# A change to a kernel

A Trainium2 kernel in raw Bass. Each change is traced through the code before it is run; then its result is given, and at the end why.

## The inputs

From the reference program:

~~~python
D_MODEL = 1024
BATCH = 1
SEQ = 1024
DEPTH = 1
D_MIX = D_MODEL
D_POOL = D_MIX // 2
POOL_WINDOWS = (2, 4, 8, 16)
N_POOL_GROUPS = len(POOL_WINDOWS)
POOL_GROUP = D_POOL // N_POOL_GROUPS
HEAD_DIM = 64
D_ATTN = D_MIX - D_POOL
N_HEADS = D_ATTN // HEAD_DIM
N_KV_HEADS = 2
GQA_GROUP = N_HEADS // N_KV_HEADS
D_KV = N_KV_HEADS * HEAD_DIM
WINDOW = 128
BLOCK = 128
IN_WIDTHS = (D_POOL, D_POOL, D_ATTN, D_KV, D_KV, D_ATTN)
D_IN = sum(IN_WIDTHS)
EPS = 1e-6
NEG_INF = -1e30
CHUNK = 64
Q_BLOCK = 128
H_FOX = 8
H_CHK = 8
W_FOX = H_FOX * HEAD_DIM
W_CHK = H_CHK * HEAD_DIM
LEFT_CHUNKS = 8
MAX_REL = 128
N_REL = 2 * MAX_REL + 1
N_BRANCH = 2
D_FF = 4 * D_MODEL
NEG = -1e30
N_IN = 3 * W_FOX + H_FOX + 3 * W_CHK + N_BRANCH * D_MODEL
SPLITS = tuple(np.cumsum([W_FOX, W_FOX, W_FOX, H_FOX, W_CHK, W_CHK, W_CHK]).tolist())
_drawn_inputs = setup_inputs
def setup_inputs(seed=0):
    out = dict(first_inputs(seed))
    for name, value in second_inputs(seed + 1).items():
        if name != "x":
            out[name + "_2"] = value
    return out
def setup_inputs(seed=0):
    import zlib
    import numpy as np
    out = dict(_drawn_inputs(seed))
    spreads = {}
    factors = {'attn_sinks': 5.432,
     'norm1_2': 8.0,
     'rel_bias_2': 3.264,
     'norm2_2': 3.597,
     'final_norm_2': 2.673}
    for name, (base, spread) in spreads.items():
        noise = np.random.default_rng([zlib.crc32(name.encode()), seed]).standard_normal(out[name].shape)
        drawn = base * np.exp(spread * noise) if base else spread * noise
        out[name] = __import__('jax').numpy.asarray(drawn.astype(out[name].dtype))
    for name, factor in factors.items():
        out[name] = (out[name] * factor).astype(out[name].dtype)
    return out
~~~

## The kernel

This version passes the check below. Parts that the changes do not touch are left out, as marked.

~~~python
import concourse.bass as bass
from concourse import mybir
from contextlib import ExitStack
F32 = mybir.dt.float32
F32R = mybir.dt.float32r
ALU = mybir.AluOpType
ACT = mybir.ActivationFunctionType
EPS = 1e-6
NEG = -1e30
BIG = 3.0e38
H = 512
ROUNDS = 6
# ... lines 13 to 21 left out
def dve_shared(n):
    return Shared(75 + 1.04 * n)
# ... lines 24 to 40 left out
    def raised(self, name, *what, by=1):
        if name not in self.sems:
            self.sems[name] = self.scope.enter_context(self.nc.semaphore(name))
        self.count[name] = self.count.get(name, 0) + by
        self.value[(name,) + what] = (name, self.count[name])
        return (name if self.counting else self.sems[name]), by
    def landed(self, name, *what):
        return self.raised(name, *what, by=16)
    def also(self, new, *old):
        if self.counting:
            self.other[new] = old
    def at(self, *what):
        while what in self.other:
            what = self.other[what]
        if self.counting:
            return what, 0
        name, value = self.value[what]
        return self.sems[name], value
# ... lines 59 to 62 left out
        self.engine, self.seen = engine, {}
    def wait_ge(self, sem, value):
        if self.seen.get(sem.name, 0) < value:
            self.engine.wait_ge(sem, value)
            self.seen[sem.name] = value
# ... lines 68 to 71 left out
        self.after, self.raises = [], []
    def wait_ge(self, what, value):
        self.after.append(what)
    def then_inc(self, name, by):
        self.raises.append(name)
        return self
# ... lines 78 to 86 left out
        for engine, program in programs.items():
# ... lines 88 to 140 left out
        at = [0] * len(self.streams)
# ... lines 142 to 194 left out
    at, before, last = {}, {}, {}
    for i, x in enumerate(labels):
        at[x] = (first + i) % n
        before[x] = last.get(at[x])
        last[at[x]] = x
    return at, before
def two_block_kernel(nc, xt, w1, wo1, w2, wfa, wba, wbb, wo2, wup, wdn, poolw, vec, alibi, relb,
# ... lines 202 to 211 left out
    with ExitStack() as scope:
# ... lines 213 to 277 left out
        ms_t = sb(scope, "ms_t", [128, 8])
        rs_t = sb(scope, "rs_t", [128, 8])
        Hh, Hl, xa, C, y, xb, xe, acc, hb, rsb = (
# ... lines 281 to 297 left out
        both = (0, 1)
        psum = {}
        for n in ("S0", "S1", "T0", "T1", "PV", "D0", "D1", "D2"):
            psum[n] = scope.enter_context(nc.psum_tensor(n, [128, H], F32))
        S, PV = (psum["S0"], psum["S1"]), psum["PV"]
        def cols(half):
            return slice(half * H, half * H + H)
        def quarter(q):
            return slice(q * H // 2, q * H // 2 + H // 2)
# ... lines 307 to 314 left out
        bank, before, tenant = {}, {}, {}
# ... lines 316 to 644 left out
        raised, landed, also, at = book.raised, book.landed, book.also, book.at
# ... lines 646 to 663 left out
        HB_AT, hb_before = homes(2, [("x", half, k) for half in both for k in range(1, 8)])
# ... lines 665 to 669 left out
        HB_AT.update(more_at)
        hb_before.update(more_before)
        HB = [("x3", 0, k) for k in range(1, 8)] + [("x3", 1, 0, k) for k in range(1, 8)]
        HB += [("x3", 1, 1, k) for k in range(1, 8)]
        more_at, more_before = homes(4, HB)
        HB_AT.update(more_at)
# ... lines 676 to 688 left out
        ga_slots = {"B11": slots["B11"], "B21": slots["B21"], "B22": slots["B22"]}
        for name, (half, j) in OA_PLACE.items():
            ga_slots[name] = (Gh[:, int(name[1]) - 1], Gl[:, half, 4 * j:4 * j + 4, :])
        UP_ROWS = {"B11": (0, 0), "B21": (0, 4), "B22": (1, 4)}
        fill_place = {label: s for label, s, _ in FILLS}
        spare_high, spare_low = (x.rearrange("p (j k) h -> p j (k h)", j=2) for x in slots[spare])
        last_at = [(Wh[:, i, :], Wl[:, i, :]) for i in last_whole]
# ... lines 696 to 703 stand in the diff
        def k2_ready(w, pr, half):
            for h in both:
                w.wait_ge(*at("dma_k%d%d%d" % (pr % 2, half, h), pr))
        def first_attention_over(w):
            for qt in (2, 3):
                w.wait_ge(*at("dve_o", "p1", qt, 7))
        def gates_over(w):
# ... lines 711 to 738 left out
        def hb_free(w, x):
# ... lines 740 to 742 left out
            w.wait_ge(*at("added", *x))
        def raw_free(w, x):
# ... lines 745 to 747 left out
            if x == ("n", "x2"):
                for half in both:
                    w.wait_ge(*at("pe_norm", "sums", "x2", half))
# ... lines 751 to 852 left out
        def sum_free(w, pair, n):
            p = {1: 5, 2: 6, 3: 7, 4: 3}[n]
            older = older_sum.get((pair, n))
            if older is None:
                if pair[0] == "pba":
                    bias_free(w, 16 + pair[1] % 2)
                elif pair[0] == "pga":
                    w.wait_ge(*at("pe_norm", "sums", "x1", 1))
                    w.wait_ge(*at("added", "x1", 1, 7))
                else:
                    for half in both:
                        w.wait_ge(*at("added", "x2", half, 7))
# ... lines 865 to 878 left out
        def tensor(e, w):
            def free_bank(x):
                if before[x] is not None:
                    w.wait_ge(*at("clear", *before[x]))
            def product(x, ks, high, low, operand_high, operand_low, ready, cost=227, out=None, begin=True, parts=(0, 1, 2)):
                free_bank(x)
                into = psum[bank[x]][:, :] if out is None else out
# ... lines 886 to 1072 left out
            def norm_sums(gen, half, cs, into, at_col=0, source=None):
                b0, b1 = cs.start // 128, cs.stop // 128
                source = acc[:, half, cs] if source is None else source
                for b in range(b0, b1):
                    m = e.matmul(into[:, at_col + b:at_col + b + 1], source[:, (b - b0) * 128:(b - b0 + 1) * 128],
                                 ones, start=True, stop=True)
                return m
            def norm_spread(half, cs, into):
                for b in range(cs.start // 128, cs.stop // 128):
                    m = e.transpose(into[:, b * 128:b * 128 + 128],
                                    rs_t[:, half * 4 + b:half * 4 + b + 1].broadcast_to([128, 128]), ident)
                return m
            def norms():
                every = slice(0, H)
                for gen, half in (("x", 0), ("x", 1), ("y", 0), ("x1", 0), ("y", 1), ("x1", 1), ("fg", None), ("x2", 0),
                                  ("x2", 1), ("x3", 0)):
# ... lines 1089 to 1091 left out
                    w.wait_ge(*at("squares_added", gen, half))
                    w.wait_ge(*at("ld_cst"))
                    free_bank(("n", gen, half))
                    norm_sums(gen, half, every, PV).then_inc(*raised("pe_norm", "sums", gen, half))
                    yield 4 * 112 + 350
                    w.wait_ge(*at("pool_norm", gen, half))
                    norm_spread(half, every, PV).then_inc(*raised("pe_norm", "spread", gen, half))
                    yield 4 * 109
                for q in both:
                    x, into = ("x3", 1, q), psum["T1" if q == 0 else "T0"]
                    b = (quarter(q).stop - quarter(q).start) // 128
                    w.wait_ge(*at("squares_added", *x))
                    w.wait_ge(*at("clear", *tenant["T1" if q == 0 else "T0"]))
# ... lines 1105 to 1114 stand in the diff
                    if q == 1:
                        free_bank(("n", "x3", 1))
                        norm_spread(1, quarter(q), PV).then_inc(*raised("pe_norm", "spread", "copy"))
                        yield b * 109
            def forget():
                for half in both:
                    p = 32 * half
                    w.wait_ge(*at("act_squares", ("fg", half)))
                    if half == 0:
                        free_bank(("fg",))
                    for b in range(4):
                        m = e.transpose(PV[:, (half * 4 + b) * 16:(half * 4 + b) * 16 + 16],
                                        fT[half][:, b * 128:b * 128 + 128], cst[p:p + 16, p:p + 16])
                    m.then_inc(*raised("pe_norm", "forget", half))
# ... lines 1129 to 1131 left out
                w.wait_ge(*at("act_squares", "fat"))
                w.wait_ge(*at("ld_triu"))
                e.matmul(PV[:, 0:64], triu[:, :], L2, start=True, stop=True)
                e.matmul(PV[:, 64:128], ones.broadcast_to([128, 128]), L2, start=True, stop=True).then_inc(*raised("pe_norm", "cumulated"))
                yield 900
                w.wait_ge(*at("dve_forget", "cq"))
                e.transpose(PV[0:64, 128:256], cq[:, :, :].rearrange("p h b -> p (h b)"), ident).then_inc(
                    *raised("pe_norm", "cq"))
                yield 109
            def scores():
                for qt, b in ROWS1:
# ... lines 1143 to 1148 left out
                    free_bank(x)
# ... lines 1150 to 1201 left out
            def values():
                for i, (qt, b) in enumerate(ROWS1):
# ... lines 1204 to 1209 left out
                    for kb, part in todo:
                        m = e.matmul(PV[:, 0:256], Vs[:, qt // 2, b - 1 + kb, :], PTa[:, i % 2, part, kb * 256:kb * 256 + 256],
# ... lines 1212 to 1214 left out
                for hd, j in UNITS:
                    pr, hh = hd // 2, hd % 2
                    groups = GROUPS2[hd, j]
                    for g, lay in enumerate(groups):
                        w.wait_ge(*at("dve_pt", "t2", hd, j, g))
                        if g == 0:
                            free_bank(("p2", hd, j))
# ... lines 1222 to 1225 left out
                        for i, (kb, qs, o) in enumerate(lay):
                            for part in (0, 1):
                                m = e.matmul(PV[:, qs[0] * 128:qs[-1] * 128 + 128], V2[pr % 2][:, hh, kb, :],
# ... lines 1229 to 1240 left out
            return {"pe_norm": (0, 0, norms()), "pe_pv": (1, 400, values()), "pe_tr": (2, 400, turned()),
                    "pe_qk": (3, 400, scores()), "pe_dense": (4, 0, dense()), "pe_warm": (9, 0, warm())}
        def vector(e, w):
            every = slice(0, H)
            def add_squares(gen, half, k, cs=every, name="dve_squares"):
                x = gen + (k,)
                w.wait_ge(*at("act_squares", *x))
                w.wait_ge(*at("added", *gen, k - 1))
                if gen == ("x", 1) and k > 2:
                    w.wait_ge(*at("pool_norm", "x", 0))
                also(("added",) + x, name, *x)
                e.tensor_tensor(acc[:, half, cs], acc[:, half, cs], hb[:, HB_AT[x], cs], ALU.add).then_inc(
                    *raised(name, *x))
            def squares():
                order = [("x", 0), ("x", 1), ("y", 0), ("x1", 0), ("y", 1), ("x1", 1), ("x2", 0), ("x2", 1), ("x3", 0)]
                for gen in order:
                    also(("added",) + gen + (0,), "act_squares", *gen, 0)
                    also(("squares_added",) + gen, "added", *gen, 7)
# ... lines 1259 to 1266 stand in the diff
                e.tensor_scalar(ms_t[:, half * 4 + b0:half * 4 + b1], into[:, b0:b1], 1.0 / 1024, EPS, ALU.mult, ALU.add
                                ).then_inc(*raised("dve_norm", "mean", *x))
            def norms():
                w.wait_ge(*at("ld_vec"))
                e.tensor_scalar(sm[:, 0:8], vc[:, SINK:SINK + 8], -1.0, None, ALU.mult).then_inc(*raised("dve_norm", "sinks"))
                yield dve(8)
                w.wait_ge(*at("ld_vec"))
                e.tensor_scalar(sm[:, 8:12], vc[:, PSC:PSC + 4], 0.5, None, ALU.mult).then_inc(*raised("dve_norm", "scales"))
                yield dve(4)
                for half in both:
                    mean(("x", half), half, every, PV)
                    yield 100
                for half in both:
                    mean(("y", half), half, every, PV)
                    yield 100
                    for k in range(8):
                        w.wait_ge(*at("pe_norm", "spread", "y", half))
                        w.wait_ge(*at("clear", "y", half, k))
                        e.scalar_tensor_tensor(y[:, half, k, :], y[:, half, k, :], vc[:, G_POST + k:G_POST + k + 1], PV[:, :],
                                               ALU.mult, ALU.mult).then_inc(*raised("dve_norm", "y", half, k))
                        yield dve(H) + 50
                    also(("clear", "n", "y", half), "dve_norm", "y", half, 7)
                    mean(("x1", half), half, every, PV)
                    yield 100
                    for k in range(8):
                        w.wait_ge(*at("pe_norm", "spread", "x1", half))
                        w.wait_ge(*at("x1_spilled", half, k // 2))
                        e.scalar_tensor_tensor(xb[:, half, k, :], xb[:, half, k, :],
                                               vc[:, G_N1 + k:G_N1 + k + 1], PV[:, :], ALU.mult, ALU.mult).then_inc(
                            *raised("dve_norm", "h1", half, k))
                        yield dve(H) + 50
                    also(("clear", "n", "x1", half), "dve_norm", "h1", half, 7)
                for half in both:
                    mean(("x2", half), half, every, PV)
                    yield 100
                    for k in range(8) if half == 0 else (0, 4, 1, 5, 2, 6, 3, 7):
                        xk = xe[:, half, k, :]
                        w.wait_ge(*at("pe_norm", "spread", "x2", half))
                        w.wait_ge(*at("x2_spilled", half, k))
                        e.scalar_tensor_tensor(xk, xk, vc[:, G_N2 + k:G_N2 + k + 1], PV[:, :], ALU.mult, ALU.mult).then_inc(
                            *raised("dve_norm", "h2", half, k))
                        yield dve(H) + 50
                    also(("clear", "n", "x2", half), "dve_norm", "h2", half, 7)
                mean(("x3", 0), 0, every, PV)
# ... lines 1311 to 1323 stand in the diff
                        if i % 3 != 1:
                            w.wait_ge(*at("hi", "c", half, k))
                            also(("lo", "c", half, k), "dve_norm_lo", "c", half, k)
                            e.tensor_tensor(Hl[:, half, k, :], C[:, half, k, :], Hh[:, half, k, :].bitcast(F32),
                                            ALU.subtract).then_inc(*raised("dve_norm_lo", "c", half, k))
                            yield dve_shared(H)
                for half in both:
                    for k in range(8):
# ... lines 1332 to 1335 left out
                        yield dve_shared(H)
                for half, k in MIXED:
                    w.wait_ge(*at("hi", "m", half, k))
                    also(("lo", "m", half, k), "dve_norm_lo", "m", half, k)
                    e.scalar_tensor_tensor(Ml[:, half, k, :], gbv(k, half), 0.5, Mh[:, half, k, :].bitcast(F32),
                                           ALU.mult, ALU.subtract).then_inc(*raised("dve_norm_lo", "m", half, k))
                    yield dve_shared(H)
                for half in both:
                    for k in range(8) if half == 0 else (0, 4, 1, 5, 2, 6, 3, 7):
# ... lines 1345 to 1348 left out
                        yield dve_shared(H)
            def input_lows(half):
                for k in range(8):
# ... lines 1352 to 1355 left out
                    e.scalar_tensor_tensor(Hl[:, half, k, :], xa[:, half, k, :], vc[:, G_PRE + k:G_PRE + k + 1],
                                           Hh[:, half, k, :].bitcast(F32), ALU.mult, ALU.subtract).then_inc(
                        *raised("dve_x%d" % half, k))
                    yield dve_shared(H)
            def residuals():
                for half in both:
                    for k in range(8):
                        w.wait_ge(*at("dve_norm", "y", half, k))
                        w.wait_ge(*at("ld_xb", half, k // 2))
                        e.tensor_tensor(xb[:, half, k, :], xb[:, half, k, :], y[:, half, k, :], ALU.add).then_inc(
                            *raised("dve_residual", half, k))
                        yield dve_shared(H)
            def forget_gate():
                ft, z = fat[:, :, 0:16], fat[:, :, 16:24]
                m_, a_ = fat[:, :, 0:8], fat[:, :, 8:16]
                w.wait_ge(*at("act_squares", "fat"))
                e.tensor_tensor(z, fat[:, :, 0:8], fat[:, :, 8:16], ALU.add).then_inc(*raised("dve_forget", "z"))
                yield Shared(200)
                w.wait_ge(*at("dve_forget", "z"))
                e.tensor_tensor(z, z, vc[:, FB:FB + 8].unsqueeze(1).broadcast_to([128, 8, 8]), ALU.add).then_inc(
# ... lines 1376 to 1383 left out
                w.wait_ge(*at("act_squares", "exp"))
                e.tensor_scalar(a_, a_, 1.0, None, ALU.add).then_inc(*raised("dve_forget", "one"))
                yield Shared(200)
                w.wait_ge(*at("act_squares", "ln"))
# ... lines 1388 to 1390 left out
                for b in range(1, 7):
                    if b == 1:
                        w.wait_ge(*at("act_squares", "totals"))
                    else:
                        w.wait_ge(*at("dve_forget", "total", b - 1))
                    e.tensor_tensor(LL[:, :, b], LL[:, :, b - 1], LL[:, :, b], ALU.add).then_inc(
                        *raised("dve_forget", "total", b))
                    yield Shared(200)
                sums = PV[:, 0:64].rearrange("p (h b) -> p h b", h=8)
                w.wait_ge(*at("dve_forget", "total", 6))
                e.tensor_copy(cq[:, :, 0:1], sums[:, :, 0:1]).then_inc(*raised("dve_forget", "cq0"))
                yield Shared(200)
                w.wait_ge(*at("dve_forget", "total", 6))
                e.tensor_tensor(cq[:, :, 1:8], sums[:, :, 1:8], LL[:, :, 0:7], ALU.add).then_inc(*raised("dve_forget", "cq"))
                yield Shared(200)
            def maxima():
                for i, (qt, b) in enumerate(ROWS1):
# ... lines 1408 to 1411 left out
                    for hh in range(2):
# ... lines 1413 to 1419 left out
                        w.wait_ge(*at("dve_norm", "sinks"))
# ... lines 1421 to 1426 left out
                    e.tensor_tensor(t2c, nm, vc[:, SINK + 2 * qt:SINK + 2 * qt + 2], ALU.add).then_inc(
                        *raised("dve_max", x, "sink"))
                    yield Shared(80)
                for hd, j in UNITS:
                    for qb in (2 * j, 2 * j + 1):
# ... lines 1432 to 1434 left out
                        for c, (a0, a1) in enumerate(row_cuts(hd, qb)):
# ... lines 1436 to 1453 left out
                            e.tensor_tensor_reduce(buf[:, a0:a1], psum[bank[x]][:, 0:a1 - a0], bias[:, a0:a1], -1.0, start,
                                                   ALU.add, ALU.min, nm).then_inc(*raised("dve_max", x))
                            yield dve(a1 - a0) + 80
                            start = nm
            def normalised():
                for i, (qt, b) in enumerate(ROWS1):
# ... lines 1460 to 1463 left out
                    e.tensor_tensor(ls, ls, es, ALU.add).then_inc(*raised("dve_normalise", "sum", qt, b))
# ... lines 1465 to 1469 left out
                    e.tensor_scalar(SPs[:, i % 4, 0, lo:256], SPs[:, i % 4, 0, lo:256], ri[:, 0:1], None, ALU.mult).then_inc(
                        *raised("dve_normalise", "row", qt, b))
                    yield dve2(n)
                for hd, j in UNITS:
                    for qb in (2 * j, 2 * j + 1):
# ... lines 1475 to 1481 left out
                        e.tensor_scalar(buf, buf, ri, None, ALU.mult).then_inc(*raised("dve_normalise", "row2", hd, qb))
# ... lines 1483 to 1504 left out
            def outputs():
# ... lines 1506 to 1517 left out
                for i, (hd, j) in enumerate(UNITS):
# ... lines 1519 to 1521 left out
                    e.tensor_tensor(osb[0:64, i % 2, :], PV[0:64, 0:256], osb[0:64, i % 2, :], ALU.add).then_inc(
                        *raised("dve_o", *x))
                    yield dve(256)
            def evacuated():
                def scaled(x, half):
# ... lines 1527 to 1529 left out
                    e.tensor_tensor(b, b, rsb[:, half, :], ALU.mult).then_inc(*raised("dve_evac", "scaled", x))
                def query_lows(x, Q, cs):
                    b = projected_rows(x)
                    for h in range(2):
# ... lines 1534 to 1536 left out
                        e.scalar_tensor_tensor(Q(h)[s[0]:s[1], cs], b[r[0]:r[1], :], 0.125,
                                               Q(h)[r[0]:r[1], cs].bitcast(F32), ALU.mult, ALU.subtract).then_inc(
# ... lines 1539 to 1557 left out
                def silu(x, half):
# ... lines 1559 to 1561 left out
                    e.scalar_tensor_tensor(t, t, 1.0, psum[bank[x]][:, :], ALU.add, ALU.mult).then_inc(
                        *raised("dve_evac", x, "silu"))
                    yield dve(H)
                def attention_gate(x, i, half):
# ... lines 1566 to 1570 left out
                    e.scalar_tensor_tensor(ct, ct, 0.5, tg[:, TG_AT[x], :], ALU.mult, ALU.mult).then_inc(
                        *raised("dve_evac", x, "gated"))
                    yield dve_shared(H)
                for x in TOGETHER + EVAC1:
# ... lines 1575 to 1583 left out
                    elif kind == "v":
# ... lines 1585 to 1592 left out
                        e.tensor_tensor(vt[:, :], psum[bank[x]][:, :], rsb[:, half, :], ALU.mult).then_inc(
# ... lines 1594 to 1609 left out
                    else:
# ... lines 1611 to 1614 left out
                        w.wait_ge(*at("dve_norm", "scales"))
# ... lines 1616 to 1618 left out
                        e.scalar_tensor_tensor(C[:, half, g, :], psum[bank[x]][:, :], sm[:, 8 + g:9 + g],
                                               tg[:, TG_AT[t], :], ALU.mult, ALU.mult).then_inc(*raised("dve_evac", x))
# ... lines 1621 to 1747 left out
            def branch_a(n2):
# ... lines 1749 to 1756 left out
                for p, *_ in group[label]:
# ... lines 1758 to 1766 left out
                    elif p in (6, 7):
# ... lines 1768 to 1776 left out
                        e.tensor_tensor(dst, b, p1, ALU.add).then_inc(*raised("dve_evac", x))
                        yield dve(H)
                    elif p == 4:
# ... lines 1780 to 1782 left out
                        e.tensor_tensor(p1, b, p1, ALU.add).then_inc(*raised("dve_evac", x))
# ... lines 1784 to 1786 left out
                    else:
# ... lines 1788 to 1790 left out
                        e.tensor_tensor(dst, b, dst, ALU.add).then_inc(*raised("dve_evac", x))
# ... lines 1792 to 1794 left out
            def up(g):
# ... lines 1796 to 1801 left out
                def square(i):
                    w.wait_ge(*at("dve_evac", label, "sum", i))
                    e.scalar_tensor_tensor(one(i), one(i), 0.0, one(i), ALU.max, ALU.mult).then_inc(
                        *raised("dve_evac", label, "f", i))
                for p, *_ in group[label]:
# ... lines 1807 to 1809 left out
                    elif p == 2:
                        also(("clear",) + x, "dve_evac", label, "f", 0)
                        w.wait_ge(*at("act_evac", x))
                        e.scalar_tensor_tensor(one(0), of(p), 0.0, one(0), ALU.max, ALU.mult).then_inc(
                            *raised("dve_evac", label, "f", 0))
                        yield dve(H)
                    elif p in (6, 7):
# ... lines 1817 to 1827 left out
                        e.tensor_tensor(u2 if p == 6 else u3, of(p), p1, ALU.add).then_inc(*raised("dve_evac", x))
                        yield dve(H)
                        if p == 6 and g == 0:
                            w.wait_ge(*at("dve_evac", x))
                            w.wait_ge(*at("act_evac", label + (3,)))
                            e.tensor_tensor(one(7), one(7), u2, ALU.add).then_inc(*raised("dve_evac", label, "c12"))
                            yield dve_shared(H)
                    elif p == 5:
# ... lines 1836 to 1839 left out
                        e.tensor_tensor(one(2), of(p), u3, ALU.add).then_inc(*raised("dve_evac", label, "sum", 2))
# ... lines 1841 to 1843 left out
                        if g == 0:
                            also(("clear",) + x, "dve_evac", label, "sum", 7)
                            w.wait_ge(*at("dve_evac", label, "c12"))
                            e.tensor_tensor(one(7), of(p), one(7), ALU.add).then_inc(*raised("dve_evac", label, "sum", 7))
# ... lines 1848 to 1850 left out
                    elif p == 4:
# ... lines 1852 to 1854 left out
                        e.tensor_tensor(one(1), of(p), p1, ALU.add).then_inc(*raised("dve_evac", label, "sum", 1))
# ... lines 1856 to 1858 left out
                    else:
# ... lines 1860 to 1863 left out
                        e.tensor_tensor(one(7), of(p), u2, ALU.add).then_inc(*raised("dve_evac", label, "sum", 7))
# ... lines 1865 to 1867 left out
            def plus_x(x, half, n, cs):
# ... lines 1869 to 1872 left out
                e.tensor_tensor(xk, psum[bank[x]][:, 0:cs.stop - cs.start], xk, ALU.add).then_inc(
# ... lines 1874 to 1909 left out
            def branch_operand():
                for k in both:
# ... lines 1912 to 1920 left out
                    for into, a, b, name, was in (((0, 0), (1, 0), (0, 0), "T1", None), ((1, 0), (1, 1), (1, 0), "T3", "T1"),
# ... lines 1922 to 1926 left out
                        e.tensor_tensor(o[into], o[a], o[b], ALU.subtract).then_inc(*raised("dve_sums", name, k))
# ... lines 1928 to 1937 left out
                for k in range(4):
                    x = {(half, j): xe[:, half, k + 4 * j, :] for half in both for j in both}
                    for into, a, b, name, was in (((0, 0), (1, 0), (0, 0), "T1", None), ((1, 0), (1, 1), (1, 0), "T3", "T1"),
# ... lines 1941 to 1943 left out
                        if name == "T1":
                            w.wait_ge(*at("dve_norm", "h2", 1, k))
                        elif name == "T3":
                            w.wait_ge(*at("dve_norm", "h2", 1, k + 4))
                        if was:
                            w.wait_ge(*at("dve_sums", "up", was, k))
                        e.tensor_tensor(x[into], x[a], x[b], ALU.subtract).then_inc(*raised("dve_sums", "up", name, k))
                        yield dve_shared(H)
            def gate_operand():
                for k in range(4):
                    x = {(half, j): xb[:, half, k + 4 * j, :] for half in both for j in both}
                    for into, a, b, name, was in (((0, 0), (1, 0), (0, 0), "T1", None), ((1, 0), (1, 1), (1, 0), "T3", "T1"),
# ... lines 1956 to 1958 left out
                        if name == "T1":
                            w.wait_ge(*at("dve_norm", "h1", 1, k))
                        elif name == "T3":
                            w.wait_ge(*at("dve_norm", "h1", 1, k + 4))
                        if was:
                            w.wait_ge(*at("dve_gsums", was, k))
                        e.tensor_tensor(x[into], x[a], x[b], ALU.subtract).then_inc(*raised("dve_gsums", name, k))
# ... lines 1966 to 1999 left out
            def final():
                def scale(half, k, cs, into, *spread):
                    xk = xe[:, half, k, cs]
                    w.wait_ge(*at("pe_norm", "spread", *spread))
                    e.scalar_tensor_tensor(xk, xk, vc[:, G_FIN + k:G_FIN + k + 1], into[:, cs], ALU.mult, ALU.mult).then_inc(
# ... lines 2005 to 2012 left out
                for k0 in (2, 5):
                    xk = xe[:, 1, k0:k0 + 3, quarter(1)]
                    w.wait_ge(*at("pe_norm", "spread", "x3", 1, 1))
                    w.wait_ge(*at("act_final", k0 + 2))
                    e.tensor_tensor(xk, xk, psum["T0"][:, quarter(1)].unsqueeze(1).broadcast_to([128, 3, H // 2]), ALU.mult
                                    ).then_inc(*raised("dve_final", "x3", 1, 1, k0))
                    yield dve(3 * H // 2)
            streams = {"dve_norm": (0, 0, norms()), "dve_norm_lo": (0, 0, norm_lows()),
# ... lines 2021 to 2031 left out
        def scalar(e, w):
            def squares():
                def square(x, half, k, src, cs, into):
                    i = e.activation(into, src[:, half, k, cs], ACT.Square)
                    i.then_inc(*raised("act_squares", *x))
# ... lines 2037 to 2047 left out
                yield from rows("x3", 0, xe, square)
                for q in both:
                    for n in range(8):
                        x = ("x3", 1, q, n)
                        w.wait_ge(*at("dve_evac", ("d", n, 1, q), 1, n))
                        if n == 0:
                            into = acc[:, 1, quarter(q)]
                            if q == 0:
                                sums_free(w, "x3", 1)
                            else:
                                w.wait_ge(*at("added", "x3", 1, 0, 7))
# ... lines 2059 to 2066 stand in the diff
                if x[0] == "x3":
                    for step in (16, 17):
                        sums_read(w, step)
                hb_free(w, x)
            def sums_read(w, step):
                for pair in dict.fromkeys(pair for *_, pair in group["dn", step]):
                    for p, _, _, _, of in group["dn", step]:
                        if of == pair and p in WEIGHT_SUM:
                            w.wait_ge(*at("w_lo", ("dn", step, p)))
            def sums_free(w, gen, half):
                if gen == "x":
                    return
                if gen == "y":
                    w.wait_ge(*at("pe_norm", "sums", "x", half))
                    first_attention_over(w)
                elif gen == "x1":
                    w.wait_ge(*at("pe_norm", "sums", "y", half))
                elif gen == "x2":
                    w.wait_ge(*at("pe_norm", "sums", "x1", half))
# ... lines 2086 to 2088 left out
            def rows(gen, half, src, square):
                for k in range(8):
# ... lines 2091 to 2105 left out
                    if k == 0:
                        sums_free(w, gen, half)
                        into = acc[:, half, :]
                    else:
                        into = hb[:, HB_AT[x], :]
# ... lines 2111 to 2117 left out
            def forget():
                ft, a_ = fat[:, :, 0:16], fat[:, :, 8:16]
                for half in both:
                    x = ("fg", half)
                    w.wait_ge(*at("dense", *x))
                    w.wait_ge(*at("added", "x1", 1, 7))
                    also(("clear",) + x, "act_squares", x)
                    e.copy(fT[half], psum[bank[x]][0:16, :]).then_inc(*raised("act_squares", x))
                    yield act(H)
                for half in both:
                    w.wait_ge(*at("pe_norm", "forget", half))
                w.wait_ge(*at("added", "x1", 1, 7))
                e.copy(ft, PV[:, 0:128].rearrange("p (b c) -> p b c", b=8)).then_inc(*raised("act_squares", "fat"))
                yield act(128)
                w.wait_ge(*at("dve_forget", "abs"))
                e.activation(a_, a_, ACT.Exp, scale=-1.0).then_inc(*raised("act_squares", "exp"))
                yield 300
                w.wait_ge(*at("dve_forget", "one"))
                e.activation(a_, a_, ACT.Ln).then_inc(*raised("act_squares", "ln"))
                yield 1600
                w.wait_ge(*at("pe_norm", "cumulated"))
                e.copy(LL[:, :, :], PV[:, 64:128].rearrange("p (h b) -> p h b", h=8)).then_inc(*raised("act_squares", "totals"))
                yield act(64)
                w.wait_ge(*at("pe_norm", "cq"))
                also(("clear", "fg"), "act_squares", "cq")
                e.activation(triu[0:64, :], PV[0:64, 128:256], ACT.Copy, scale=-1.0).then_inc(*raised("act_squares", "cq"))
                yield act(128)
            def norms():
                for half in both:
                    w.wait_ge(*at("pe_norm", "spread", "x", half))
                    also(("rsb", half), "act_norm", "rsb", half)
                    also(("clear", "n", "x", half), "act_norm", "rsb", half)
                    e.copy(rsb[:, half, :], PV[:, :]).then_inc(*raised("act_norm", "rsb", half))
# ... lines 2151 to 2158 left out
                for half in both:
                    for k in range(8):
                        w.wait_ge(*at("dve_norm", "h1", half, k))
# ... lines 2162 to 2172 left out
                for half in both:
                    for k in range(8) if half == 0 else (0, 4, 1, 5, 2, 6, 3, 7):
                        w.wait_ge(*at("dve_norm", "h2", half, k))
# ... lines 2176 to 2257 left out
            def outputs():
# ... lines 2259 to 2272 left out
                for i, (hd, j) in enumerate(UNITS):
# ... lines 2274 to 2279 left out
                    e.copy(osb[0:64, i % 2, :], PV[64:128, 0:256]).then_inc(*raised("act_o", *x))
# ... lines 2281 to 2424 left out
            def gates(g):
                label, n = ("ga", g), n_plain + 2 * g
                for p in [p for p, *_ in group[label]] if g else (2, 7, 6, 5, 4, 3):
# ... lines 2428 to 2432 left out
                    elif p == 2:
# ... lines 2434 to 2436 left out
                        else:
                            w.wait_ge(*at("pe_norm", "forget", 1))
# ... lines 2439 to 2507 left out
            def final():
                for n in range(8):
                    xk = xe[:, 1, n, quarter(1)]
                    w.wait_ge(*at("dve_evac", ("d", n, 1, 1), 1, n))
                    w.wait_ge(*at("act_squares", "x3", 1, 1, n))
                    e.activation(xk, xk, ACT.Copy, scale=vc[:, G_FIN + n:G_FIN + n + 1]).then_inc(*raised("act_final", n))
                    yield act(H // 2) + 60
                w.wait_ge(*at("pe_norm", "spread", "copy"))
                w.wait_ge(*at("added", "x3", 1, 0, 7))
                w.wait_ge(*at("pe_norm", "spread", "x3", 1, 0))
                e.copy(acc[:, 1, 0:H // 2], PV[:, quarter(1)]).then_inc(*raised("act_final", "spread"))
# ... lines 2519 to 2522 left out
            def last_store(i):
                if i == 0:
                    for n in range(2):
                        w.wait_ge(*at("pool_squares", "scaled", n))
                    e.dma_start(out[1, :, 0:2, quarter(1)], xe[:, 1, 0:2, quarter(1)]).then_inc(*landed("dma_last0"))
                    yield load(256)
                else:
                    w.wait_ge(*at("dve_final", "x3", 1, 1, 5))
                    e.dma_start(out[1, :, 7:8, quarter(1)], xe[:, 1, 7:8, quarter(1)]).then_inc(*landed("dma_last1"))
                    yield load(128)
            streams = {"act_norm": (0, 0, norms()), "act_squares": (1, 0, squares()), "act_exp": (2, 0, exponentials()),
# ... lines 2534 to 2543 left out
        def gpsimd(e, w):
            def norms():
# ... lines 2546 to 2548 left out
                yield 300
                w.wait_ge(*at("pool_norm", "power"))
                e.tensor_tensor(rs_t[:, 0:4], sm[:, 12:16], vt[:, 0:4], ALU.pow).then_inc(*raised("pool_norm", "first"))
                yield 1500
                w.wait_ge(*at("pool_norm", "first"))
                for x in (("x", 0), ("x", 1), ("y", 0), ("x1", 0), ("y", 1), ("x1", 1), ("x2", 0), ("x2", 1), ("x3", 0),
                          ("x3", 1, 0), ("x3", 1, 1)):
# ... lines 2556 to 2562 stand in the diff
                    yield 1050
            def weights(x, name="pool_weights"):
                src, high, low, n = conversion(x)
                n //= 4
                for i in range(4):
                    cs = slice(i * n, i * n + n)
                    w.wait_ge(*at("w_hi", x))
                    also(("w_lo", x), name, x, i)
# ... lines 2571 to 2585 left out
            def bias():
                for hd in range(16):
                    s = hd % 2
                    if fox(hd):
                        for qb in range(8):
# ... lines 2591 to 2599 left out
                            e.tensor_scalar(buf, nb[:, s, 0:nk], 1.0, cap, ALU.mult, ALU.add).then_inc(
# ... lines 2601 to 2626 left out
            def mixed():
                for half, n in MIXED:
                    w.wait_ge(*at("dve_evac", ("bb", n, half)))
                    w.wait_ge(*at("dve_evac", "ma", half, n))
                    e.tensor_tensor(gbv(n, half), gbv(n, half), ma(n, half), ALU.add).then_inc(
                        *raised("pool_mixed", half, n))
                    yield pool2(H)
            def differences():
# ... lines 2635 to 2652 left out
                for step in P1_STEPS:
# ... lines 2654 to 2658 left out
                    e.tensor_tensor(xk, xk, tg[:, step % 2, :], ALU.add).then_inc(*raised("pool_sums", "p1", step))
                    yield pool2(H)
            def weight_sums():
                for label, mine in group.items():
                    for pair in dict.fromkeys(of for *_, of in mine):
# ... lines 2664 to 2667 left out
                        for n, out_, a, b, op in ((1, sx[1], A21, A22, ALU.add), (2, sx[2], sx[1], A11, ALU.subtract),
# ... lines 2669 to 2673 left out
                            if n != 1:
                                w.wait_ge(*at("ld_w", pair + (0,)))
                            if n in (2, 4):
                                w.wait_ge(*at("pool_wsums", pair, n // 2))
                            sum_free(w, pair, n)
                            e.tensor_tensor(out_, a, b, op).then_inc(*raised("pool_wsums", pair, n))
                            yield pool2(128 * kn)
# ... lines 2681 to 2687 stand in the diff
                        w.wait_ge(*at("added", "x3", 1, q, k - 1))
                        also(("added",) + x, "pool_squares", *x)
                        e.tensor_tensor(acc[:, 1, quarter(q)], acc[:, 1, quarter(q)], hb[:, HB_AT[x], quarter(q)], ALU.add
                                        ).then_inc(*raised("pool_squares", *x))
                        yield pool2(H // 2)
                for n in range(2):
                    xk = xe[:, 1, n, quarter(1)]
                    w.wait_ge(*at("act_final", "spread"))
                    w.wait_ge(*at("act_final", n))
                    e.tensor_tensor(xk, xk, acc[:, 1, 0:H // 2], ALU.mult).then_inc(*raised("pool_squares", "scaled", n))
# ... lines 2698 to 2701 left out
        def sync(e, w):
# ... lines 2703 to 2798 left out
            def triangle():
                w.wait_ge(*at("added", "x1", 1, 7))
# ... lines 2801 to 2819 left out
            def decay():
                w.wait_ge(*at("act_squares", "cq"))
# ... lines 2822 to 2946 left out
            def store(i):
                half, k0, k1, cs = STORES[i]
                if half == 0:
                    w.wait_ge(*at("dve_final", "x3", 0, k1 - 1))
                else:
                    w.wait_ge(*at("dve_final", "x3", *((1, 0, k1 - 1) if cs.start == 0 else (1, 1, k0))))
# ... lines 2953 to 3074 left out
~~~

## The check

Each version is built for the chip and then run in the instruction-level simulator with its race detector on. The run must end, and the outputs must be finite and agree with the reference within bounds. A version can fail by a data race, a semaphore race, a deadlock, NaN or inf, wrong values, a read of memory that it has not written, or a refusal by the build. The simulator fills memory that was never written with NaN and refuses most reads of bytes that still belong to an earlier tile.

## Change 1, to the kernel above

~~~diff
--- before.py
+++ after.py
@@ -696,8 +696,6 @@
         last_at += [(spare_high[:, i, :], spare_low[:, i, :]) for i in both]
         def operand_slots(label):
             return {"ba": oa_slots, "ga": ga_slots}.get(label[0], slots)
-        def last_square():
-            return hb[:, HB_AT["x3", 1, 1, 7], quarter(1)]
         def k1_ready(w, half):
             for h in both:
                 w.wait_ge(*at("dma_k0%d%d" % (half, h), "k1"))
@@ -1105,10 +1103,13 @@
                     norm_sums(x, 1, quarter(q), into).then_inc(*raised("pe_norm", "sums", *x))
                     yield b * 112 + 350
                     if q == 1:
-                        w.wait_ge(*at("square_alone"))
-                        w.wait_ge(*at("dve_norm", "mean", *x))
-                        norm_sums(x, 1, quarter(q), into, 4, last_square()).then_inc(*raised("pe_norm", "sums", "alone"))
-                        yield b * 112 + 350
+                        for n in (6, 7):
+                            w.wait_ge(*at("act_squares", "x3", 1, 1, n))
+                            if n == 7:
+                                free_bank(("n", "x3", 1))
+                            norm_sums(x, 1, quarter(q), into if n == 6 else PV, 2 if n == 6 else 0, hb[:, HB_AT["x3", 1, 1, n], quarter(1)]).then_inc(
+                                *raised("pe_norm", "sums", "alone", n))
+                            yield b * 112 + 350
                     w.wait_ge(*at("pool_norm", *x))
                     norm_spread(1, quarter(q), into).then_inc(*raised("pe_norm", "spread", *x))
                     yield b * 109
@@ -1259,8 +1260,6 @@
                     for k in range(1, 8):
                         add_squares(gen, gen[1], k)
                         yield dve_shared(H)
-                add_squares(("x3", 1, 1), 1, 6, quarter(1))
-                yield dve_shared(H // 2)
             def mean(x, half, cs, into):
                 b0, b1 = cs.start // 128, cs.stop // 128
                 w.wait_ge(*at("pe_norm", "sums", *x))
@@ -1311,13 +1310,15 @@
                 yield 100
                 mean(("x3", 1, 0), 1, quarter(0), psum["T1"])
                 yield 100
+                w.wait_ge(*at("pe_norm", "sums", "alone", 6))
                 mean(("x3", 1, 1), 1, quarter(1), psum["T0"])
                 yield 100
-                w.wait_ge(*at("pe_norm", "sums", "alone"))
-                w.wait_ge(*at("dve_norm", "mean", "x3", 1, 1))
-                e.scalar_tensor_tensor(ms_t[:, 6:8], psum["T0"][:, 6:8], 1.0 / 1024, ms_t[:, 6:8], ALU.mult, ALU.add
-                                       ).then_inc(*raised("dve_norm", "mean", "alone"))
-                yield 100
+                for n, sums in ((6, psum["T0"][:, 4:6]), (7, PV[:, 2:4])):
+                    w.wait_ge(*at("pe_norm", "sums", "alone", n))
+                    w.wait_ge(*at("dve_norm", "mean", *(("x3", 1, 1) if n == 6 else ("alone", 6))))
+                    e.scalar_tensor_tensor(ms_t[:, 6:8], sums, 1.0 / 1024, ms_t[:, 6:8],
+                                           ALU.mult, ALU.add).then_inc(*raised("dve_norm", "mean", "alone", n))
+                    yield 100
             def norm_lows():
                 for half in both:
                     for i, k in enumerate(K_CAT):
@@ -2059,8 +2060,6 @@
                         else:
                             into = hb[:, HB_AT[x], quarter(q)]
                             staged(w, x)
-                        if q == 1 and n == 7:
-                            also(("square_alone",), "act_squares", *x)
                         square(x, 1, n, xe, quarter(q), into)
                         yield act(H // 2)
             def staged(w, x):
@@ -2556,7 +2555,7 @@
                     half = x[1]
                     cs = slice(0, 4) if len(x) == 2 else slice(2 * x[2], 2 * x[2] + 2)
                     c = slice(half * 4 + cs.start, half * 4 + cs.stop)
-                    w.wait_ge(*at("dve_norm", "mean", *(("alone",) if x == ("x3", 1, 1) else x)))
+                    w.wait_ge(*at("dve_norm", "mean", *(("alone", 7) if x == ("x3", 1, 1) else x)))
                     w.wait_ge(*at("pool_norm", "power"))
                     e.tensor_tensor(rs_t[:, c], ms_t[:, c], sm[:, 12:12 + cs.stop - cs.start], ALU.pow).then_inc(
                         *raised("pool_norm", *x))
@@ -2681,7 +2680,7 @@
             def squares():
                 for q in both:
                     also(("added", "x3", 1, q, 0), "act_squares", "x3", 1, q, 0)
-                    also(("squares_added", "x3", 1, q), "added", "x3", 1, q, 7 if q == 0 else 6)
+                    also(("squares_added", "x3", 1, q), "added", "x3", 1, q, 7 if q == 0 else 5)
                     for k in range(1, 8 if q == 0 else 6):
                         x = ("x3", 1, q, k)
                         w.wait_ge(*at("act_squares", *x))
~~~

### Trace

**Step 1. The diff, hunk by hunk.**
- Hunk 1 removes `last_square()`, the view of `hb` for ("x3",1,1,7).
- Hunk 2 (TensorE `norms`, q = 1) replaces one "alone" sum by two. n = 6 goes into T0 with at_col 2. n = 7 goes into PV with at_col 0, after `free_bank(("n","x3",1))`. The keys become ("pe_norm","sums","alone",n).
- Hunk 3 removes the VectorE add of square 6 into `acc`.
- Hunk 4 (VectorE `norms`) adds a wait on "alone",6 before the mean. Two updates of `ms_t[:, 6:8]` follow, from `T0[:, 4:6]` and `PV[:, 2:4]`.
- Hunk 5 removes the alias "square_alone".
- Hunk 6 makes the GpSimd `pow` for ("x3",1,1) wait on ("dve_norm","mean","alone",7).
- Hunk 7 moves "squares_added" for q = 1 from added 6 to added 5.

**Step 2. Columns.** quarter(1) is slice(256, 512), so b0 = 2 and b1 = 4. `norm_sums` writes `into[:, at_col + b]`.
- The main sum has at_col 0 and writes T0 columns 2, 3. `mean` reads `into[:, b0:b1]`, that is 2:4, and writes `ms_t[:, 6:8]`.
- n = 6 has at_col 2 and writes T0 columns 4, 5. VectorE reads `T0[:, 4:6]`.
- n = 7 has at_col 0 and writes PV columns 2, 3. VectorE reads `PV[:, 2:4]`.

The source slices are `(b - b0) * 128`, that is 0:128 and 128:256 of a 256-wide view. Every read column has its writer.

**Step 3. Is each square counted once?** ScalarE writes square 0 into `acc[:, 1, quarter(1)]`. The GpSimd loop `range(1, 8 if q == 0 else 6)` adds k = 1..5 for q = 1. With hunk 3 gone, square 6 enters only through T0[4:6] and square 7 only through PV[2:4]. EPS is added once, in `mean`, and both updates scale by 1/1024. "added",...,5 is aliased by `also(("added",) + x, "pool_squares", *x)` at k = 5. All eight terms appear once each.

**Step 4. PSUM written-bits.** Each matmul has `start=True, stop=True` and a single output column. The Trainium skill, PSUM — Partial Sum Buffer, states that such a matmul clears the bank's bits but not its data, and that unwritten bytes stay readable. Columns 2, 3 of T0 therefore survive the n = 6 matmuls. No matmul here accumulates.

**Step 5. The removed alias ("added","x3",1,1,6).** It was defined only by the removed `add_squares` call. `hb_free` waits on `at("added", *x)` for a slot's earlier tenant. The list HB has 21 entries over 4 slots, with ("x3",1,1,k) at index 13 + k.
- k = 6 is index 19, slot 3. k = 7 is index 20, slot 0.
- Index 19 would be followed in its slot by index 23, which does not exist, so no later tenant names it.
- The predecessors are index 15 (k = 2) and index 16 (k = 3), both still added on GpSimd.

The printed uses of "added","x3",1 name q = 0, k = 7, or k − 1 ≤ 4 in the GpSimd loop. The head of `hb_free` is left out, and no printed line asks for the missing key. The removed call's waits served only its own add.

**Step 6. hb reads by TensorE.** Each new read waits on ("act_squares","x3",1,1,n), raised on the `activation` that writes that slot's quarter(1). Slots 3 and 0 have no later square in this list. The operand is an `hb` view as stationary input against `ones`, and the output is PSUM, which is TensorE's legal target.

**Step 7. Bank T0.** The order on TensorE is main sum, n = 6, n = 7 (PV), then `norm_spread` into T0.
- The old wait on the mean before the alone sum is gone. Could TensorE write columns 4, 5 while VectorE reads 2:4? The new line `w.wait_ge(*at("pe_norm", "sums", "alone", 6))` stands before `mean`, so the mean starts after the last n = 6 matmul. The same page states that matmuls complete in program order, so the increment on the last one covers both.
- VectorE reads T0 in the mean and in the n = 6 update. The next T0 write, the spread, waits on ("pool_norm","x3",1,1). That waits on mean "alone",7, which waits on "alone",6, which waits on the mean.

T0 is ordered in both directions.

**Step 8. Bank PV, the new write.** Who used PV before? The tenant sequence is left out, as is the code that fills `before`. `free_bank(("n","x3",1))` waits on "clear" of the tenant before it. The final PV write already uses the same key, to overwrite columns 256:512 of the bank.

The previous printed writer is the ("x3",0) spread, read by `final.scale` for half 0 through `into[:, cs]`. A "clear" alias names the last reader of the whole bank in every printed case, for example `also(("clear", "n", "x2", half), "dve_norm", "h2", half, 7)`. The alias for "x3",0 lies in left-out lines. On the printed lines the new write sits behind the wait that frees the bank.

**Step 9. Bank PV, afterwards.** VectorE reads `PV[:, 2:4]` after ("sums","alone",7). The "copy" spread writes PV after the T0 spread in TensorE order. That T0 spread waits on ("pool_norm","x3",1,1), which follows mean "alone",7. ScalarE reads `PV[:, quarter(1)]` only after "spread","copy". No two engines meet on the bank.

**Step 10. Does the earlier free_bank make a cycle?** The wait moves from after the T0 spread to before the n = 7 sum, so it now gates mean "alone",7, the `pow` and the T0 spread. The half-0 scaling waits on ("pe_norm","spread","x3",0), raised earlier in the same TensorE stream. It runs in `final`, a VectorE stream apart from `norms`. The printed dependence of `final` on ("spread","x3",1,1) is its last loop, `for k0 in (2, 5)`, which comes after the left-out lines. The merging of streams is left out; `Recorder`-style `self.after.append(what)` shows that it collects each instruction's waits by name. No printed wait makes half-0 scaling depend on the q = 1 chain.

The new wait before the mean needs "alone",6, which needs the main sum and square 6. Neither depends on `dve_norm` for q = 1.

**Step 11. ms_t and semaphores.** The mean writes `ms_t[:, 6:8]`, and each update waits on the preceding write through `dve_norm`. The same-engine read-after-write therefore has a semaphore. Each update has one PSUM tensor input, the most VectorE permits. `raised` counts "pe_norm" and "dve_norm" up by one more each, and `at` looks values up by key. One engine raises each semaphore. The old keys "sums","alone" and "mean","alone" lose their printed users in hunks 4 and 6.

**Step 12. acc.** The main sum reads `acc[:, 1, quarter(1)]` after added 5, now the last write there. ScalarE's later copy goes to `acc[:, 1, 0:H // 2]`, a different range with unchanged waits.

**Step 13. Weighing.** No fault follows from the printed lines. The riskiest new access is the n = 7 write into `PV[:, 2:4]`, closed by `free_bank(("n", "x3", 1))` before it and by the `pool_norm` chain after it. Next is the T0 write beside the mean, closed by the wait on "alone",6. The remaining risk lies in left-out lines: a cycle through the earlier bank wait, or a use of the removed alias. The version is expected to pass.

Verdict before the run: it passes the check (chance of passing: 85 in 100).

### Result

The version passed the check.

## Why change 1 passed

A near version failed with a data race:

~~~text
PsumBankConflict: PSUM bank conflict (core 0): PE WRITE(T0) and the earlier DVE READ(T0) both use PSUM bank 2, partitions 0-31, and nothing orders them: the earlier instruction is DVE instruction #2585 and engine PE is only synchronized with DVE instructions through #2583.
Prior Instruction I-16294 : DVE TensorScalarPtr wait:S[pe_norm]>=25 out=[dt.float32@ms_t_set+6:[[8, 128], [1, 2]]] in=[dt.float32@T0_set+2:[[512, 128], [1, 2]], 0.0009765625, 0.000001] op0=AluOpType.mult reverse0=False op1=AluOpType.add reverse1=False apply_transpose=False is_tensor_scalar_addr=False is_scalar_tensor_tensor=False is_tensor_tensor_scan=False negate_second_output=False  update:S[dve_norm]++1
[cut]
~~~

From that version to this one:

~~~diff
--- before.py
+++ after.py
@@ -1106,5 +1106,7 @@
                         for n in (6, 7):
                             w.wait_ge(*at("act_squares", "x3", 1, 1, n))
-                            norm_sums(x, 1, quarter(q), into, 2 * (n - 5), hb[:, HB_AT["x3", 1, 1, n], quarter(1)]).then_inc(
+                            if n == 7:
+                                free_bank(("n", "x3", 1))
+                            norm_sums(x, 1, quarter(q), into if n == 6 else PV, 2 if n == 6 else 0, hb[:, HB_AT["x3", 1, 1, n], quarter(1)]).then_inc(
                                 *raised("pe_norm", "sums", "alone", n))
                             yield b * 112 + 350
@@ -1309,10 +1311,11 @@
                 mean(("x3", 1, 0), 1, quarter(0), psum["T1"])
                 yield 100
+                w.wait_ge(*at("pe_norm", "sums", "alone", 6))
                 mean(("x3", 1, 1), 1, quarter(1), psum["T0"])
                 yield 100
-                for n in (6, 7):
+                for n, sums in ((6, psum["T0"][:, 4:6]), (7, PV[:, 2:4])):
                     w.wait_ge(*at("pe_norm", "sums", "alone", n))
                     w.wait_ge(*at("dve_norm", "mean", *(("x3", 1, 1) if n == 6 else ("alone", 6))))
-                    e.scalar_tensor_tensor(ms_t[:, 6:8], psum["T0"][:, 2 * n - 8:2 * n - 6], 1.0 / 1024, ms_t[:, 6:8],
+                    e.scalar_tensor_tensor(ms_t[:, 6:8], sums, 1.0 / 1024, ms_t[:, 6:8],
                                            ALU.mult, ALU.add).then_inc(*raised("dve_norm", "mean", "alone", n))
                     yield 100
~~~

The weak place is bank T0. The Trainium skill, PSUM — Partial Sum Buffer, states the rule: two engines on one bank × quadrant at once collide, even on disjoint columns.

The earlier passing kernel held the extra sum behind `w.wait_ge(*at("dve_norm", "mean", *x))`. Change 1 drops that wait.

In the near version both extra sums went into T0, with at_col `2 * (n - 5)`: columns 4, 5 and 6, 7. `mean` read columns 2:4 after only the main sum. The message names that read: `ms_t_set+6` written from `T0_set+2`, with scalars 0.0009765625 and 0.000001. It does not say which TensorE write is the other party; on the printed lines it is one of the two extra sums, since the T0 spread is ordered behind the mean.

Two edits keep this version right. `w.wait_ge(*at("pe_norm", "sums", "alone", 6))` puts the mean after the n = 6 matmuls. `into if n == 6 else PV` takes n = 7 off T0, where nothing would order it against the mean or the n = 6 update (that variant not run). In PV, `free_bank(("n", "x3", 1))` precedes the write.

The later spreads into T0 and PV follow the wait on ("pool_norm","x3",1,1), which follows ("dve_norm","mean","alone",7), the last of the VectorE reads of these sums.

On a chip. No chip run of this version is shown, and a pass in the simulator leaves that open.

The trace in hindsight. Step 7 decided it, naming the dropped wait and the new wait on "alone",6; steps 8 and 9 covered PV.

Step 5 is false in one list: "k − 1 ≤ 4 in the GpSimd loop". For q = 0, k − 1 reaches 6, and the "squares_added" alias names q = 1, k = 5. No printed use names ("x3",1,1,6), so the finding stands.

Step 10's "`Recorder`-style" was a guess. Its "The wait moves" is false: `free_bank(("n", "x3", 1))` is added before the n = 7 sum, and the call before the "copy" spread stays. Step 5 (slot numbers, head of `hb_free`), step 8 (`before`, the "clear" alias) and step 10 (stream merging) rested on left-out lines. The pass settles, for the build and simulator, that the earlier `free_bank` makes no cycle and the removed alias is not needed.

To carry over. When extra matmul sums are placed in spare columns of a PSUM bank that VectorE also reads, check that each new write is ordered against every read of that bank, whatever the columns. If a TensorE wait on a reader is removed, find what replaces it: a wait on the reader's side, another TensorE wait that follows the read through a chain (as the one on `pool_norm` does for the T0 spread), or the move to another freed bank, for example.
